# A change to a kernel

A Trainium2 kernel in Tile for eight cores. Each change is traced through the code before it is run; then its result is given, and at the end why.

## The inputs

From the reference program:

~~~python
D_MODEL = 2048
BATCH = 1
SEQ = 256
DEPTH = 1
HEAD_DIM = 128
N_HEAD_SLOTS = 8
DILATED_GROUPS = ((128, 1), (512, 4), (2048, 16))
N_GROUPS = len(DILATED_GROUPS)
ATTN_WIDTH = N_HEAD_SLOTS * HEAD_DIM
POOL_WINDOWS = (2, 4, 8, 16)
N_POOL_GROUPS = len(POOL_WINDOWS)
POOL_WIDTH = D_MODEL // 2
POOL_GROUP = POOL_WIDTH // N_POOL_GROUPS
N_BRANCHES = 2
SPLIT_SIZES = (N_GROUPS * ATTN_WIDTH,
               N_GROUPS * ATTN_WIDTH,
               N_GROUPS * ATTN_WIDTH,
               ATTN_WIDTH,
               POOL_WIDTH,
               POOL_WIDTH,
               N_BRANCHES * D_MODEL)
IN_WIDTH = sum(SPLIT_SIZES)
DEEPNORM_ALPHA = (2.0 * DEPTH) ** 0.25
DEEPNORM_BETA = (8.0 * DEPTH) ** -0.25
LN_EPS = 1e-5
NEG_INF = -1e30
kernel_name = "hybrid_dilated_attn_pool_gated_deepnorm"
_drawn_inputs = setup_float32
def setup_float32(seed: int = 0) -> dict:
    key = jax.random.key(0)
    ks = jax.random.split(key, 11)
    f32 = jnp.float32
    x = jax.random.normal(ks[0], (BATCH, SEQ, D_MODEL), f32)
    w_in = jax.random.normal(ks[1], (DEPTH, D_MODEL, IN_WIDTH), f32) * D_MODEL ** -0.5
    b_gate = jax.random.normal(ks[2], (DEPTH, N_BRANCHES * D_MODEL), f32) * 0.02
    w_pool = jax.random.normal(ks[3], (DEPTH, N_POOL_GROUPS, POOL_GROUP, POOL_GROUP), f32) * POOL_GROUP ** -0.5
    pool_scale = 1.0 + 0.02 * jax.random.normal(ks[4], (DEPTH, POOL_WIDTH), f32)
    w_proj_attn = jax.random.normal(ks[5], (DEPTH, ATTN_WIDTH, D_MODEL), f32) * ATTN_WIDTH ** -0.5 * DEEPNORM_BETA
    w_proj_pool = jax.random.normal(ks[6], (DEPTH, POOL_WIDTH, D_MODEL), f32) * POOL_WIDTH ** -0.5 * DEEPNORM_BETA
    w_out = jax.random.normal(ks[7], (DEPTH, D_MODEL, D_MODEL), f32) * D_MODEL ** -0.5 * DEEPNORM_BETA
    ln_gamma = 1.0 + 0.02 * jax.random.normal(ks[8], (DEPTH, D_MODEL), f32)
    ln_beta = 0.02 * jax.random.normal(ks[9], (DEPTH, D_MODEL), f32)
    return {"x": x, "w_in": w_in, "b_gate": b_gate, "w_pool": w_pool, "pool_scale": pool_scale,
            "w_proj_attn": w_proj_attn, "w_proj_pool": w_proj_pool, "w_out": w_out,
            "ln_gamma": ln_gamma, "ln_beta": ln_beta}
def setup_float32(seed=0):
    import zlib
    import numpy as np
    out = dict(_drawn_inputs(seed))
    spreads = {}
    factors = {'b_gate': 8.0,
     'pool_scale': 8.0,
     'w_proj_attn': 3.109,
     'ln_gamma': 2.862,
     'ln_beta': 2.783}
    for name, (base, spread) in spreads.items():
        noise = np.random.default_rng([zlib.crc32(name.encode()), seed]).standard_normal(out[name].shape)
        drawn = base * np.exp(spread * noise) if base else spread * noise
        out[name] = __import__('jax').numpy.asarray(drawn.astype(out[name].dtype))
    for name, factor in factors.items():
        out[name] = (out[name] * factor).astype(out[name].dtype)
    return out
def setup_inputs():
    return {k: jnp.asarray(v).astype(jnp.bfloat16) for k, v in setup_float32(0).items()}
~~~

## The kernel

This version passes the check below.

~~~python
import concourse.bass as bass
import concourse.tile as tile
from concourse import mybir
from concourse.libnrt import (
    TRN2_NUM_CORES_PER_NODE as NODE,
    PhysicalAddress,
    get_dma_mask_from_physical,
    logical_to_physical_core_id,
)
F32 = mybir.dt.float32
BF16 = mybir.dt.bfloat16
I32 = mybir.dt.int32
ACTF = mybir.ActivationFunctionType
ALU = mybir.AluOpType
AX = mybir.AxisListType
ET = mybir.EngineType
ALPHA = 2.0 ** 0.25
EPS = 1e-5
SCALE = 128.0 ** -0.5
ALLC = ("core_a", "core_b", "hbm")
def input_shard_spec():
    return {
        "w_pool": (None, ("core_a", "core_b"), None, "hbm"),
        "pool_scale": (None, ALLC),
        "w_proj_attn": (None, None, ALLC),
        "w_proj_pool": (None, None, ALLC),
        "w_out": (None, None, ALLC),
        "ln_gamma": (None, ALLC),
        "ln_beta": (None, ALLC),
    }
def kernel(tc, ins, outs):
    nc = tc.nc
    x, w_in, out = ins["x"], ins["w_in"], outs[0]
    wcol = w_in[0].rearrange("(k p) (n c) -> p k n c", p=128, c=256)
    with (
        tc.sbuf_pool(name="sb", bufs=1) as sb,
        tc.sbuf_pool(name="wp", bufs=4) as wp,
        tc.psum_pool(name="ps", bufs=1) as ps,
        tc.manual_schedule(engines={ET.PE, ET.SP, ET.Activation, ET.Pool, ET.DVE}),
    ):
        def S(shape, dt, name):
            return sb.tile(shape, dt, name=name)
        def P(shape, dt, tag, name):
            return ps.tile(shape, dt, name=name, tag=tag)
        mm = nc.tensor.matmul
        x_sb = [S([128, 2, 256], BF16, f"x{i}") for i in range(2)]
        xT = [S([128, 2, 256], BF16, f"xT{i}") for i in range(2)]
        xq = S([128, 128], BF16, "xq")
        xTq = S([128, 128], BF16, "xTq")
        every_q = S([128, 8, 128], BF16, "every_q")
        xo = S([128, 256], BF16, "xo")
        xTo = S([128, 256], BF16, "xTo")
        xTh = S([128, 256], BF16, "xTh")
        every_x = S([128, 8, 2, 128], BF16, "every_x")
        xTp = S([128, 8, 2, 128], BF16, "xTp")
        xres = S([128, 2, 256], BF16, "xres")
        wpool = S([128, 2, 128], BF16, "wpool")
        gam = S([128, 256], BF16, "gam")
        bet = S([128, 256], BF16, "bet")
        prm = S([128, 5], BF16, "prm")
        cmf = S([128, 2, 4, 256], BF16, "cmf")
        va = S([128, 2, 2, 128], BF16, "va")
        vb = S([128, 2, 128], BF16, "vb")
        uo = S([128, 2, 128], BF16, "uo")
        pks = S([128, 2, 256], BF16, "pks")
        every_ya = S([128, 8, 256], BF16, "every_ya")
        every_yp = S([128, 8, 256], BF16, "every_yp")
        every_m = [[S([128, 8, 128], BF16, f"every_m{j}{t}") for t in range(2)] for j in range(2)]
        every_st = [S([128, 8, 6], F32, f"every_st{t}") for t in range(2)]
        every_o = [[S([128, 2, 256], BF16, f"every_o{t}{d}") for d in range(4)] for t in range(2)]
        shared = [every_q, every_x, cmf, va, vb, uo, pks, every_ya, every_yp, *every_m[0], *every_m[1], *every_st, *every_o[0], *every_o[1]]
        ident = S([128, 128], BF16, "ident")
        ones = S([128, 512], BF16, "ones")
        nc.gpsimd.memset(ones[:], 1.0)
        nc.gpsimd.affine_select(ident[:], ones[:, 0:128], [[-1, 128]], ALU.is_equal, 0.0, base=0, channel_multiplier=1)
        def ld_x(eng, i):
            eng.dma_start(out=x_sb[i][:], in_=x[0, :, i * 256:(i + 1) * 256].rearrange("(t p) c -> p t c", p=128))
        def arms(engines):
            for arm in tc.SwitchCoreId(engines, n=4 * NODE):
                phys = [logical_to_physical_core_id(lg, arm.node_id_4 & 1, trn_type="TRN2") for lg in range(NODE)]
                lg = phys.index(arm.pa.phys)
                yield arm, phys, lg, lg % 8
        wdma = nc.sync.dma_start
        w0 = [wp.tile([128, 4, 2, 256] if i == 2 else [128, 2, 4, 256], BF16, name=("cm0", "cm1", "tm0", "cm2")[i], tag="w") for i in range(4)]
        ld_x(nc.sync, 0)
        for arm, phys, lg, rank in arms([ET.SP]):
            p_, h_ = divmod(rank, 2)
            c0, cz = h_ * 12 + p_, h_ * 8 + 36 + p_
            def static_cm(i, w):
                for kk in range(2):
                    wdma(out=w[:, kk, 0:3, :], in_=wcol[:, 2 * i + kk, c0:c0 + 9:4, :])
                wdma(out=w[:, :, 3, :], in_=wcol[:, 2 * i:2 * i + 2, cz, :])
            w = w0[0]
            wdma(out=w[:, 0, 0:3, :], in_=wcol[:, 0, c0:c0 + 9:4, :])
            wdma(out=w[:, :, 3, :], in_=wcol[:, 0:2, cz, :])
            ld_x(nc.sync, 1)
            wdma(out=xq[:], in_=x[0, h_ * 128:h_ * 128 + 128, 512 + p_ * 128:640 + p_ * 128])
            wdma(out=w[:, 1, 0:3, :], in_=wcol[:, 1, c0:c0 + 9:4, :])
            static_cm(1, w0[1])
            wdma(out=xo[:], in_=x[0, h_ * 128:h_ * 128 + 128, 1024 + p_ * 256:1280 + p_ * 256])
            for kk in (0, 2):
                for b, n in enumerate((h_ * 4 + 28 + p_, h_ * 16 + 24 + p_)):
                    wdma(out=w0[2][:, kk:kk + 2, b, :], in_=wcol[:, kk:kk + 2, n, :])
            static_cm(2, w0[3])
        pid = nc.sync.partition_id()
        pair = pid // 2
        hb = pid % 2
        wt = dict(zip((("cm", 0), ("cm", 1), ("tm", 0), ("cm", 2)), w0))
        def ld_cm(i):
            w = wt["cm", i] = wp.tile([128, 2, 4, 256], BF16, name=f"cm{i}", tag="w")
            for kk in range(2):
                wdma(out=w[:, kk, 0:3, :], in_=wcol[:, 2 * i + kk, bass.ds(hb * 12 + pair, 3, step=4), :])
                if kk == 0:
                    wdma(out=w[:, :, 3, :], in_=wcol[:, 2 * i:2 * i + 2, bass.ds(hb * 8 + 36 + pair, 1), :].rearrange("p k n c -> p k (n c)"))
        def ld_tm(i):
            w = wt["tm", i] = wp.tile([128, 4, 2, 256], BF16, name=f"tm{i}", tag="w")
            wdma(out=w[:, :, 0, :], in_=wcol[:, 4 * i:4 * i + 4, bass.ds(hb * 4 + 28 + pair, 1), :].rearrange("p k n c -> p k (n c)"))
            wdma(out=w[:, :, 1, :], in_=wcol[:, 4 * i:4 * i + 4, bass.ds(hb * 16 + 24 + pair, 1), :].rearrange("p k n c -> p k (n c)"))
        def ld_g(i):
            w = wt["g", i] = wp.tile([128, 4, 2, 256], BF16, name=f"g{i}", tag="w")
            return [
                wdma(out=w[:, :, b, :], in_=wcol[:, 4 * i:4 * i + 4, bass.ds(pid + 48 + 8 * b, 1), :].rearrange("p k n c -> p k (n c)"))
                for b in range(2)]
        def ld_p(i):
            w = wt["p", i] = S([128, 8, 256], BF16, "p1") if i == 1 else wp.tile([128, 8, 256], BF16, name=f"p{i}", tag="w")
            src = (ins["w_proj_attn"][0], ins["w_proj_pool"][0], ins["w_out"][0, 0:1024], ins["w_out"][0, 1024:2048])[i]
            v = src.rearrange("(r p) d -> p r d", p=128)
            n = 4 if i < 2 else 2
            return [wdma(out=w[:, h:h + n, :], in_=v[:, h:h + n, :]) for h in range(0, 8, n)]
        def ld_small(i):
            if i == 0:
                for a in range(2):
                    wdma(out=wpool[:, a], in_=ins["w_pool"][0, 0, a * 128:(a + 1) * 128])
                for b in range(2):
                    wdma(out=prm[:, 2 * b:2 * b + 2],
                         in_=ins["b_gate"][0, b * 2048:(b + 1) * 2048].rearrange("(h j c) -> c h j", h=8, c=128)[:, bass.ds(pid, 1), :].rearrange("c h j -> c (h j)"))
                wdma(out=prm[:, 4:5], in_=ins["pool_scale"][0].rearrange("(c a) -> c a", a=1))
            elif i == 1:
                wdma(out=xres[:], in_=x[0].rearrange("(t p) (h c) -> p t h c", p=128, h=8)[:, :, bass.ds(pid, 1), :].rearrange("p t h c -> p t (h c)"))
            else:
                return [wdma(out=gam[:], in_=ins["ln_gamma"][0].partition_broadcast(128)),
                        wdma(out=bet[:], in_=ins["ln_beta"][0].partition_broadcast(128))]
        loads = [(ld_cm, i) for i in range(3, 8)] + [(ld_tm, i) for i in range(1, 4)] + [
            (ld_g, 0), (ld_g, 1), (ld_small, 0), (ld_g, 2), (ld_g, 3), (ld_p, 0), (ld_p, 1), (ld_p, 2), (ld_small, 1), (ld_p, 3)]
        def after(dmas, insts):
            for d in dmas:
                for i in insts:
                    tc.add_manual_dep(d.ins, i.ins.name, mybir.DependencyInfo(mybir.DependencyClass.Sync, mybir.DependencyReason.DATA),
                                      reason="keep the DMA queues free for an exchange")
        def load_next():
            nxt = loads.pop(0)
            dmas = nxt[0](*nxt[1:])
            if loads and loads[0][0] is ld_small:
                load_next()
            return dmas
        vpid = nc.vector.partition_id()
        Di = [S([128, 256], I32, f"Di{b}") for b in range(2)]
        for b in range(2):
            nc.gpsimd.iota(Di[b][:], [[-1, 256]], base=b, channel_multiplier=2)
        Ei = S([128, 128], I32, "Ei")
        nc.gpsimd.iota(Ei[:], [[-1, 128]], base=0, channel_multiplier=1)
        obi = S([128, 256], I32, "obi")
        nc.gpsimd.iota(obi[:], [[1, 256]], base=1, channel_multiplier=0)
        Bi = [S([128, 256], I32, f"Bi{b}") for b in range(2)]
        for b in range(2):
            nc.gpsimd.iota(Bi[b][:], [[1, 256]], base=-128 * b, channel_multiplier=-1)
        epst = S([128, 1], F32, "epst")
        nc.gpsimd.memset(epst[:], 4 * EPS)
        w4 = S([128, 4], F32, "w4")
        for g, w in enumerate((2, 4, 8, 16)):
            nc.gpsimd.memset(w4[:, g:g + 1], float(w))
        Df = S([128, 256], F32, "Df")
        mask = S([128, 2, 512], F32, "mask")
        ge = S([128, 256], F32, "ge")
        tmpi = S([128, 128], I32, "tmpi")
        tmpf = S([128, 256], F32, "tmpf")
        wv = S([128, 1], F32, "wv")
        rc = S([128, 256], F32, "rc")
        band = [S([128, 256], BF16, f"band{b}") for b in range(2)]
        Bf = S([128, 256], F32, "Bf")
        b1 = S([128, 256], F32, "b1")
        def const_a(b):
            nc.vector.tensor_copy(Df[:], Di[b][:])
            nc.vector.tensor_scalar(tmpf[:], Df[:], 128.0, None, ALU.is_le)
            nc.vector.scalar_tensor_tensor(mask[:, b, 0:256], Df[:], 0.0, tmpf[:], ALU.is_ge, ALU.mult)
        def const_b():
            nc.vector.tensor_copy(Df[:, 0:128], Ei[:])
            nc.vector.tensor_scalar(ge[:, 0:128], Df[:, 0:128], 0.0, None, ALU.is_ge)
            for g in (1, 2):
                nc.vector.tensor_scalar(tmpi[:], Ei[:], (0, 1, 7)[g], None, ALU.bitwise_and)
                nc.vector.tensor_copy(tmpf[:, 0:128], tmpi[:])
                nc.vector.scalar_tensor_tensor(mask[:, 0, 128 + g * 128:256 + g * 128], tmpf[:, 0:128], 0.0, ge[:, 0:128], ALU.is_equal, ALU.mult)
        def const_c():
            nc.vector.tensor_copy(mask[:, 1, 256:512], mask[:, 0, 256:512])
            nc.vector.tensor_scalar(mask[:], mask[:], 1e30, -1e30, ALU.mult, ALU.add)
            nc.vector.tensor_copy(wv[:], w4[:, bass.ds(vpid // 2, 1)])
            nc.vector.tensor_copy(rc[:], obi[:])
            nc.vector.tensor_scalar(rc[:], rc[:], wv[:], None, ALU.min)
            nc.vector.reciprocal(rc[:], rc[:])
        def const_d(b):
            nc.vector.tensor_copy(Bf[:], Bi[b][:])
            nc.vector.tensor_scalar(b1[:], Bf[:], wv[:], None, ALU.is_lt)
            nc.vector.scalar_tensor_tensor(b1[:], Bf[:], 0.0, b1[:], ALU.is_ge, ALU.mult)
            nc.vector.tensor_tensor(b1[:], b1[:], rc[:], ALU.mult)
            nc.vector.scalar_tensor_tensor(band[b][:], Bf[:], 0.0, b1[:], ALU.is_equal, ALU.subtract)
        consts = [lambda: const_a(0), lambda: const_a(1), const_b, const_c, lambda: const_d(0), lambda: const_d(1)]
        with tc.collective(replica_groups=[list(range(8))], shared_outs=[t[:] for t in shared], sems=10) as cc:
            done = cc.sems[9]
            sent, sources = [], []
            def bcast(dst, src, k):
                inc = cc.remote_dma_broadcast_einops(dst, src, remote_sem=cc.sems[k], repeat="R p f -> S p R f", local_sem=done)
                sent.append(nc.gpsimd.remote_dma_broadcast_local_sem_inc)
                sources.append(src)
                cc.wait_inc(cc.sems[k], inc, acquire=[dst])
            def pair_exchange(k, plan, acquire):
                for arm in tc.SwitchCoreId([ET.Pool], n=4 * NODE):
                    phys = [logical_to_physical_core_id(lg, arm.node_id_4 & 1, trn_type="TRN2") for lg in range(NODE)]
                    lg = phys.index(arm.pa.phys)
                    moves = plan(lg % 2)
                    trs, used = [], 0
                    for to_mate, n, src, dst in moves:
                        pd = phys[lg ^ 1] if to_mate else phys[lg]
                        engines = ((1 << n) - 1) << used
                        used += n
                        assert get_dma_mask_from_physical(arm.pa.phys, pd) & engines == engines
                        pa = PhysicalAddress.from_phys(pd)
                        trs.append(bass.RemoteDMATransfer(
                            dma_engine_mask=engines, srcs=[src],
                            dsts=[bass.Dst(dst, rid=pa.rid, pnc=pa.pnc, write_sem=cc.sems[k].sem)],
                            alu_op=bass.HOSTGEN_ALU_COPY))
                    cc.remote_dma_fused(trs, local_sem=done)
                sent.append(16)
                sources.extend(src for _, _, src, _ in moves)
                cc.wait_inc(cc.sems[k], 16, acquire=acquire)
            px1 = P([128, 256], BF16, "b3", "px1k")
            pcm = [P([128, 2, 256], F32, f"b{s}", f"pcm{s}") for s in range(4)]
            po2 = [P([128, 256], F32, f"b{6 + t}", f"pout{t}") for t in range(2)]
            def xpose(i):
                px = P([128, 2, 256], BF16, "b5", f"px{i}")
                for kk in range(2):
                    for t in range(2):
                        nc.tensor.transpose(px[:, kk, t * 128:(t + 1) * 128], x_sb[i][:, t, kk * 128:(kk + 1) * 128], ident[:])
                nc.vector.tensor_copy(xT[i][:], px[:])
            px0 = [P([128, 128], BF16, f"b{4 + t}", f"px0{t}") for t in range(2)]
            def xpose0(kk, t, dst):
                nc.tensor.transpose(dst, x_sb[0][:, t, kk * 128:(kk + 1) * 128], ident[:])
            def xTk(k):
                if k < 4:
                    return xT[k // 2][:, k % 2, :]
                if k < 8:
                    return every_q[:, 2 * (k - 4):2 * (k - 4) + 2, :].rearrange("p a b -> p (a b)")
                p, kk = divmod(k - 8, 2)
                return every_x[:, 2 * p:2 * p + 2, kk, :]
            def xTt(k, t):
                return every_x[:, k // 2 * 2 - 8 + t, k % 2, :] if k >= 8 else xTk(k)[:, t * 128:(t + 1) * 128]
            def xTpar(k, par):
                if k < 4:
                    return xT[k // 2][:, k % 2, par::2]
                if k < 8:
                    return xTk(k)[:, par::2]
                return xTp[:, k - 8, par, :]
            def qshare():
                pxq = P([128, 128], BF16, "b4", "pxq")
                nc.tensor.transpose(pxq[:], xq[:], ident[:])
                nc.scalar.copy(xTq[:], pxq[:])
                bcast(every_q[:], xTq[:], 0)
            def xshare():
                pxo = P([128, 256], BF16, "b4", "pxo")
                for kk in range(2):
                    nc.tensor.transpose(pxo[:, kk * 128:(kk + 1) * 128], xo[:, kk * 128:(kk + 1) * 128], ident[:])
                nc.vector.tensor_copy(xTh[:], pxo[:])
            def xsend(mm_op):
                after([nc.vector.tensor_copy(xTo[:], xTh[:])], [mm_op])
                bcast(every_x[:].rearrange("p r k t -> p r (k t)"), xTo[:], 1)
            def run_consts(n):
                for _ in range(min(n, len(consts))):
                    consts.pop(0)()
            def warm(t, stop):
                mm(po2[t][:], ones[:, 0:128], ones[:, 0:256], start=True, stop=stop)
            for i in range(8):
                warm(i % 2, i < 6)
            nc.scalar.preload_act_table(ACTF.Exp)
            for t in range(2):
                xpose0(0, t, px0[t][:])
                (nc.scalar.copy if t else nc.vector.tensor_copy)(xT[0][:, 0, t * 128:(t + 1) * 128], px0[t][:])
            for t in range(2):
                xpose0(1, t, px1[:, t * 128:(t + 1) * 128])
            nc.vector.tensor_copy(xT[0][:, 1, :], px1[:])
            ptm = [P([128, 2, 2, 128], F32, f"b{4 + t}", f"ptm{t}") for t in range(2)]
            def tm_mm(i, ks=range(4)):
                for kk in ks:
                    k = 4 * i + kk
                    for t in range(2):
                        for b, xt in enumerate((xTpar(k, t), xTt(k, t))):
                            op = mm(ptm[t][:, b].rearrange("p a b -> p (a b)"), xt, wt["tm", i][:, kk, b],
                                    start=(k == 0 and b == 0), stop=(k == 15 and b == 1))
                return op
            for i in range(8):
                for kk in range(2):
                    if i == 0 and kk == 1:
                        qshare()
                        xpose(1)
                    if i == 1 and kk == 1:
                        xshare()
                    if i == 0 and kk == 0:
                        for t in range(2):
                            for s in range(4):
                                for h in range(2):
                                    mm(pcm[s][:, h, t * 128:(t + 1) * 128], w0[0][:, 0, s, h * 128:(h + 1) * 128], xT[0][:, 0, t * 128:(t + 1) * 128],
                                       start=(t == 0 and h == 0), stop=False)
                        continue
                    for s in range(4):
                        for h in range(2):
                            mm(pcm[s][:, h, :], wt["cm", i][:, kk, s, h * 128:(h + 1) * 128], xTk(2 * i + kk),
                               start=False, stop=(i == 7 and kk == 1 and h == 1))
                run_consts(1)
                if i >= 4:
                    for k in (2 * i, 2 * i + 1):
                        nc.scalar.copy(xTp[:, k - 8].rearrange("p b (h i) -> p b h i", h=2), xTk(k).rearrange("p h (i b) -> p b h i", b=2))
                if i < 7:
                    load_next()
                if i == 1:
                    xsend(tm_mm(0))
                    load_next()
            cms = S([128, 2, 4, 256], BF16, "cms")
            def by_parity(ap):
                return ap.rearrange("p a (i b) -> p a b i", b=2)
            after(load_next(), [(nc.vector.tensor_copy if s % 2 == 0 else nc.scalar.copy)(
                cms[:, :, s, :].rearrange("p a (b i) -> p a b i", b=2) if s in (1, 2) else cms[:, :, s, :],
                by_parity(pcm[s][:]) if s in (1, 2) else pcm[s][:]) for s in range(4)])
            pair_exchange(2, lambda h: [
                (True, 8, cms[:, 1 - h].rearrange("p a b -> p (a b)"), cmf[:, h].rearrange("p a b -> p (a b)")),
                (False, 8, cms[:, h].rearrange("p a b -> p (a b)"), cmf[:, h].rearrange("p a b -> p (a b)")),
            ], [cmf[:]])
            tm_mm(1)
            load_next()
            tm_mm(2, range(0, 2))
            sc = [P([128, 512], F32, f"b{2 + par}", f"sc{par}") for par in range(2)]
            for par in range(2):
                mm(sc[par][:, 0:256], cmf[:, 0, 0, par::2], cmf[:, 1, 0, :], start=True, stop=False)
                for g in (1, 2):
                    own = slice(par * 128, par * 128 + 128)
                    mm(sc[par][:, 128 + g * 128:256 + g * 128], cmf[:, 0, g, own], cmf[:, 1, g, own], start=False, stop=(g == 2))
            tm_mm(2, range(2, 4))
            load_next()
            tm_mm(3)
            sm = [S([128, 512], F32, f"sm{par}") for par in range(2)]
            mx = S([128, 2], F32, "mx")
            e = [S([128, 512], BF16, f"e{par}") for par in range(2)]
            den = S([128, 2], F32, "den")
            rden = S([128, 2], F32, "rden")
            def softmax(par):
                nc.vector.scalar_tensor_tensor(sm[par][:], sc[par][:], SCALE, mask[:, par, :], ALU.mult, ALU.add)
                nc.vector.tensor_reduce(mx[:, par:par + 1], sm[par][:], AX.X, ALU.max, negate=True)
                nc.scalar.activation(e[par][:], sm[par][:], ACTF.Exp, bias=mx[:, par:par + 1], accum_out=den[:, par:par + 1])
            def normalize(par):
                nc.vector.reciprocal(rden[:, par:par + 1], den[:, par:par + 1])
                nc.vector.tensor_scalar(e[par][:], e[par][:], rden[:, par:par + 1], None, ALU.mult)
            softmax(0)
            softmax(1)
            normalize(0)
            tms = [S([128, 2, 2, 128], BF16, f"tms{i}") for i in range(2)]
            tms_copies = [(nc.vector.tensor_copy if t == 0 else nc.scalar.copy)(tms[i][:, :, t, :], ptm[t][:, i]) for i in range(2) for t in range(2)]
            after(load_next()[1:], tms_copies[2:])
            def flat(ap):
                return ap.rearrange("p a b -> p (a b)")
            def plan_tm(h):
                moves = []
                for m in (True, False):
                    for i, dst in enumerate((va[:, 1], uo[:]) if h else (va[:, 0], vb[:])):
                        moves.append((m, 4, flat(tms[i][:, 1 - h if m else h]), flat(dst)))
                return moves
            pair_exchange(3, plan_tm, [va[:], vb[:], uo[:]])
            normalize(1)
            tz = S([128, 2, 256], F32, "tz")
            nc.scalar.activation(tz[:], cmf[:, :, 3, :], ACTF.Tanh, scale=0.5)
            sz = S([128, 2, 256], F32, "sz")
            nc.vector.scalar_tensor_tensor(sz[:], tz[:], 1.0, cmf[:, :, 3, :], ALU.add, ALU.mult)
            pg = [P([128, 2, 256], F32, f"b{j}", f"pg{j}") for j in range(2)]
            last_load = []
            def gate_mm(ks):
                for k in ks:
                    if k in (4, 10, 12):
                        last_load[:] = load_next()
                    for j in range(2):
                        for b in range(2):
                            mm(pg[j][:, b, :], wt["g", k // 4][:, k % 4, b, j * 128:(j + 1) * 128], xTk(k),
                               start=(k == 0 and b == 0), stop=(k == 15 and b == 1))
            gate_mm(range(0, 4))
            pt = [P([128, 3, 128], BF16, f"b{2 + par}", f"pt{par}") for par in range(2)]
            pt1 = P([128, 2, 64], F32, "b5", "pt1")
            at = S([128, 2, 3, 128], BF16, "at")
            at1 = S([128, 2, 64], BF16, "at1")
            for par in range(2):
                for g in range(3):
                    own = slice(0, 128) if g == 0 else slice(128 + g * 128, 256 + g * 128)
                    nc.tensor.transpose(pt[par][:, g, :], e[par][:, own], ident[:])
                (nc.scalar.copy if par else nc.vector.tensor_copy)(at[:, par], pt[par][:])
            for par in range(2):
                mm(pt1[:, par, :], e[par][:, 128:256], ident[:, 64:128], start=(par == 0), stop=(par == 1))
            nc.vector.tensor_copy(at1[:], pt1[:])
            hprm = S([128, 5], F32, "hprm")
            nc.vector.tensor_scalar(hprm[:], prm[:], 0.5, None, ALU.mult)
            gate_mm(range(4, 6))
            pp = P([128, 256], F32, "b4", "pp")
            mm(pp[:, 0:128], uo[:, 0, :], band[0][:, 0:128], start=True, stop=False)
            mm(pp[:, 128:256], uo[:, 1, :], band[1][:, 128:256], start=False, stop=False)
            mm(pp[:, 128:144], uo[:, 0, :], band[0][:, 128:144], start=False, stop=True)
            pk = S([128, 256], BF16, "pk")
            pk_op = nc.scalar.mul(pk[:], pp[:], -1.0)
            pair_exchange(8, lambda h: [(m, 8, pk[:], pks[:, h]) for m in (True, False)], [pks[:]])
            after(load_next(), [pk_op])
            po = P([128, 256], F32, "b5", "po")
            pov = po[:].rearrange("p (b i) -> p b i", b=2)
            mm(pov, vb[:, 0, :], at[:, :, 0, :], start=True, stop=False)
            mm(pov[:, :, 64:128], vb[:, 1, :], at1[:], start=False, stop=False)
            for g in (1, 2):
                for par in range(2):
                    mm(po[:, par * 128:par * 128 + 128], va[:, g - 1, par, :], at[:, par, g, :],
                       start=False, stop=(g == 2 and par == 1))
            ya = S([128, 256], BF16, "ya")
            def in_order(ap):
                return ap.rearrange("p (i b) -> p b i", b=2)
            nc.vector.scalar_tensor_tensor(in_order(ya[:]), pov, 0.5, in_order(sz[:, 0, :]), ALU.mult, ALU.mult)
            bcast(every_ya[:], ya[:], 4)
            gate_mm(range(6, 10))
            py = P([128, 256], F32, "b2", "py")
            for a in range(2):
                mm(py[:], wpool[:, a, :], pks[:, a, :], start=(a == 0), stop=(a == 1))
            yp = S([128, 256], BF16, "yp")
            yp_op = nc.vector.scalar_tensor_tensor(yp[:], py[:], hprm[:, 4:5], sz[:, 1, :], ALU.mult, ALU.mult)
            bcast(every_yp[:], yp[:], 5)
            gate_mm(range(10, 12))
            after(last_load, [yp_op])
            gate_mm(range(12, 16))
            assert not loads
            tg = [S([128, 2, 256], F32, f"tg{j}") for j in range(2)]
            for j in range(2):
                for b in range(2):
                    nc.scalar.activation(tg[j][:, b, :], pg[j][:, b, :], ACTF.Tanh, bias=hprm[:, 2 * b + j:2 * b + j + 1], scale=0.5)
            nc.scalar.preload_act_table(ACTF.Abs_reciprocal_sqrt)
            pa = [[P([128, 128], F32, (("b5", "b4"), ("b0", "b5"))[t][j], f"pa{j}{t}") for t in range(2)] for j in range(2)]
            pb = [[P([128, 128], F32, (("b3", "b2"), ("b1", "b3"))[t][j], f"pb{j}{t}") for t in range(2)] for j in range(2)]
            ma = [[S([128, 128], F32, f"ma{j}{t}") for t in range(2)] for j in range(2)]
            mb = [[S([128, 128], F32, f"mb{j}{t}") for t in range(2)] for j in range(2)]
            mg = [[S([128, 128], BF16, f"mg{j}{t}") for t in range(2)] for j in range(2)]
            for t in range(2):
                nc.scalar.mul(po2[t][:], xres[:, t, :], 2 * ALPHA)
            for t in range(2):
                tk = slice(t * 128, (t + 1) * 128)
                for j in range(2):
                    for r in range(8):
                        mm(pa[j][t][:], wt["p", 0][:, r, j * 128:(j + 1) * 128], every_ya[:, r, tk], start=(r == 0), stop=(r == 7))
                    nc.vector.scalar_tensor_tensor(ma[j][t][:], tg[j][:, 0, tk], 1.0, pa[j][t][:], ALU.add, ALU.mult)
                    for r in range(8):
                        mm(pb[j][t][:], wt["p", 1][:, r, j * 128:(j + 1) * 128], every_yp[:, r, tk], start=(r == 0), stop=(r == 7))
                    nc.vector.scalar_tensor_tensor(mb[j][t][:], tg[j][:, 1, tk], 1.0, pb[j][t][:], ALU.add, ALU.mult)
                    mg_op = nc.vector.tensor_tensor(mg[j][t][:], mb[j][t][:], ma[j][t][:], ALU.add)
                    if t == j == 0:
                        after(last_load[2:], [mg_op])
                    bcast(every_m[j][t][:], mg[j][t][:], (0, 1, 6, 7)[2 * t + j])
            after(ld_small(2), [mg_op])
            y = [S([128, 256], F32, f"y{t}") for t in range(2)]
            st6 = [S([128, 6], F32, f"st6{t}") for t in range(2)]
            mv = [S([128, 2], F32, f"mv{t}") for t in range(2)]
            rs = [S([128, 1], F32, f"rs{t}") for t in range(2)]
            yb = [S([128, 256], BF16, f"yb{t}") for t in range(2)]
            for t in range(2):
                for j in range(2):
                    for r in range(8):
                        row = 2 * r + j
                        mm(po2[t][:], every_m[j][t][:, r, :], wt["p", 2 + row // 8][:, row % 8, :],
                           start=False, stop=(j == 1 and r == 7))
            seen = [S([128, 1], F32, f"seen{t}") for t in range(2)]
            def stats(t):
                nc.vector.bn_stats(st6[t][:], po2[t][:])
                bcast(every_st[t][:], st6[t][:], 4 + 4 * t)
            def see_stats(t):
                nc.vector.tensor_copy(seen[t][:], st6[t][:, 0:1])
            def aggr(t):
                nc.vector.bn_aggr(mv[t][:], every_st[t][:].rearrange("p a b -> p (a b)"))
                nc.scalar.activation(rs[t][:], mv[t][:, 1:2], ACTF.Abs_reciprocal_sqrt, bias=epst[:])
            def center(t):
                nc.vector.scalar_tensor_tensor(y[t][:], po2[t][:], mv[t][:, 0:1], gam[:], ALU.subtract, ALU.mult)
            def see_rs(t):
                nc.vector.tensor_copy(seen[t][:], rs[t][:])
            def finish(t, cols=slice(0, 256)):
                dst = every_o[t][0][:, 0, cols] if rank == 0 else yb[t][:, cols]
                nc.vector.scalar_tensor_tensor(dst, y[t][:, cols], rs[t][:], bet[:, cols], ALU.mult, ALU.add)
            pieces = ((slice(0, 112), slice(112, 256)), (slice(0, 64), slice(64, 256)))
            for arm, phys, lg, rank in arms([ET.Pool, ET.DVE, ET.Activation]):
                pd = phys[lg - rank]
                d, r = divmod(rank, 2)
                pa_ = PhysicalAddress.from_phys(pd)
                def send(t, cols=slice(0, 256)):
                    if rank == 0:
                        return
                    cc.remote_dma_fused([bass.RemoteDMATransfer(
                        dma_engine_mask=get_dma_mask_from_physical(arm.pa.phys, pd), srcs=[yb[t][:, cols]],
                        dsts=[bass.Dst(every_o[t][d][:, r, cols], rid=pa_.rid, pnc=pa_.pnc, write_sem=cc.sems[4 * t + d].sem)],
                        alu_op=bass.HOSTGEN_ALU_COPY)], local_sem=done)
                    mine.append(bin(get_dma_mask_from_physical(arm.pa.phys, pd)).count("1"))
                    mine_from.append(yb[t][:, cols])
                n_sent, n_sources, mine, mine_from = len(sent), len(sources), [], []
                stats(0)
                see_stats(0)
                aggr(0)
                center(0)
                see_rs(0)
                finish(0, pieces[0][0])
                send(0, pieces[0][0])
                stats(1)
                finish(0, pieces[0][1])
                send(0, pieces[0][1])
                see_stats(1)
                aggr(1)
                center(1)
                see_rs(1)
                for cols in pieces[1]:
                    finish(1, cols)
                    send(1, cols)
                cc.wait_inc(done, sum(sent) + sum(mine), acquire_for_writing=sources + mine_from, block_collective=True)
                del sent[n_sent:], sources[n_sources:]
                if rank == 0:
                    for t in range(2):
                        for dd in range(4):
                            total = sum(bin(get_dma_mask_from_physical(phys[lg + 2 * dd + i], pd)).count("1") for i in range(2) if dd or i)
                            cc.wait_inc(cc.sems[4 * t + dd], 2 * total, acquire=[every_o[t][dd][:]])
            for arm in tc.SwitchCoreId([ET.SP, ET.Pool], n=4 * NODE):
                phys = [logical_to_physical_core_id(lg, arm.node_id_4 & 1, trn_type="TRN2") for lg in range(NODE)]
                if phys.index(arm.pa.phys) % 8 == 0:
                    for t in range(2):
                        for d in (0, 2, 1, 3):
                            (nc.gpsimd if d == 1 else nc.sync).dma_start(
                                out=out[0, t * 128:(t + 1) * 128, d * 512:(d + 1) * 512],
                                in_=every_o[t][d][:].rearrange("p a b -> p (a b)"))
~~~

## The check

Each version is built for the chip and then run in the instruction-level simulator with its race detector on. The run must end, and the outputs must be finite and agree with the reference within bounds. A version can fail by a data race, a semaphore race, a deadlock, NaN or inf, wrong values, a read of memory that it has not written, or a refusal by the build. The simulator fills memory that was never written with NaN and refuses most reads of bytes that still belong to an earlier tile. Tile gives a tile its slot at its first write; tiles of one tag take their slots in the order in which the code first writes them, while other ready work may be reordered; a deadlock over slots is found when the kernel is built.

## Change 1, to the kernel above

~~~diff
--- before.py
+++ after.py
@@ -25,8 +25,6 @@
         "w_proj_attn": (None, None, ALLC),
         "w_proj_pool": (None, None, ALLC),
         "w_out": (None, None, ALLC),
-        "ln_gamma": (None, ALLC),
-        "ln_beta": (None, ALLC),
     }
 def kernel(tc, ins, outs):
     nc = tc.nc
@@ -57,6 +55,8 @@
         wpool = S([128, 2, 128], BF16, "wpool")
         gam = S([128, 256], BF16, "gam")
         bet = S([128, 256], BF16, "bet")
+        gam3 = S([128, 512], BF16, "gam3")
+        bet3 = S([128, 512], BF16, "bet3")
         prm = S([128, 5], BF16, "prm")
         cmf = S([128, 2, 4, 256], BF16, "cmf")
         va = S([128, 2, 2, 128], BF16, "va")
@@ -68,7 +68,8 @@
         every_m = [[S([128, 8, 128], BF16, f"every_m{j}{t}") for t in range(2)] for j in range(2)]
         every_st = [S([128, 8, 6], F32, f"every_st{t}") for t in range(2)]
         every_o = [[S([128, 2, 256], BF16, f"every_o{t}{d}") for d in range(4)] for t in range(2)]
-        shared = [every_q, every_x, cmf, va, vb, uo, pks, every_ya, every_yp, *every_m[0], *every_m[1], *every_st, *every_o[0], *every_o[1]]
+        every_z = S([128, 2, 256], BF16, "every_z")
+        shared = [every_z, every_q, every_x, cmf, va, vb, uo, pks, every_ya, every_yp, *every_m[0], *every_m[1], *every_st, *every_o[0], *every_o[1]]
         ident = S([128, 128], BF16, "ident")
         ones = S([128, 512], BF16, "ones")
         nc.gpsimd.memset(ones[:], 1.0)
@@ -138,8 +139,11 @@
             elif i == 1:
                 wdma(out=xres[:], in_=x[0].rearrange("(t p) (h c) -> p t h c", p=128, h=8)[:, :, bass.ds(pid, 1), :].rearrange("p t h c -> p t (h c)"))
             else:
-                return [wdma(out=gam[:], in_=ins["ln_gamma"][0].partition_broadcast(128)),
-                        wdma(out=bet[:], in_=ins["ln_beta"][0].partition_broadcast(128))]
+                dmas = []
+                for own, far, src in ((gam, gam3, ins["ln_gamma"]), (bet, bet3, ins["ln_beta"])):
+                    dmas.append(wdma(out=own[:], in_=src[0].rearrange("(h c) -> h c", h=8)[bass.ds(pid, 1), :].rearrange("h c -> (h c)").partition_broadcast(128)))
+                    dmas.append(wdma(out=far[:], in_=src[0, 1536:2048].partition_broadcast(128)))
+                return dmas
         loads = [(ld_cm, i) for i in range(3, 8)] + [(ld_tm, i) for i in range(1, 4)] + [
             (ld_g, 0), (ld_g, 1), (ld_small, 0), (ld_g, 2), (ld_g, 3), (ld_p, 0), (ld_p, 1), (ld_p, 2), (ld_small, 1), (ld_p, 3)]
         def after(dmas, insts):
@@ -204,7 +208,7 @@
             nc.vector.tensor_tensor(b1[:], b1[:], rc[:], ALU.mult)
             nc.vector.scalar_tensor_tensor(band[b][:], Bf[:], 0.0, b1[:], ALU.is_equal, ALU.subtract)
         consts = [lambda: const_a(0), lambda: const_a(1), const_b, const_c, lambda: const_d(0), lambda: const_d(1)]
-        with tc.collective(replica_groups=[list(range(8))], shared_outs=[t[:] for t in shared], sems=10) as cc:
+        with tc.collective(replica_groups=[list(range(8))], shared_outs=[t[:] for t in shared], sems=11) as cc:
             done = cc.sems[9]
             sent, sources = [], []
             def bcast(dst, src, k):
@@ -471,6 +475,9 @@
                         row = 2 * r + j
                         mm(po2[t][:], every_m[j][t][:, r, :], wt["p", 2 + row // 8][:, row % 8, :],
                            start=False, stop=(j == 1 and r == 7))
+            mvl = S([128, 2, 2], F32, "mvl")
+            nb = S([128, 2], F32, "nb")
+            u3 = S([128, 2, 256], BF16, "u3")
             seen = [S([128, 1], F32, f"seen{t}") for t in range(2)]
             def stats(t):
                 nc.vector.bn_stats(st6[t][:], po2[t][:])
@@ -492,15 +499,17 @@
                 pd = phys[lg - rank]
                 d, r = divmod(rank, 2)
                 pa_ = PhysicalAddress.from_phys(pd)
+                def push(src, dst, k):
+                    mask = get_dma_mask_from_physical(arm.pa.phys, pd)
+                    cc.remote_dma_fused([bass.RemoteDMATransfer(
+                        dma_engine_mask=mask, srcs=[src],
+                        dsts=[bass.Dst(dst, rid=pa_.rid, pnc=pa_.pnc, write_sem=cc.sems[k].sem)],
+                        alu_op=bass.HOSTGEN_ALU_COPY)], local_sem=done)
+                    mine.append(bin(mask).count("1"))
+                    mine_from.append(src)
                 def send(t, cols=slice(0, 256)):
-                    if rank == 0:
-                        return
-                    cc.remote_dma_fused([bass.RemoteDMATransfer(
-                        dma_engine_mask=get_dma_mask_from_physical(arm.pa.phys, pd), srcs=[yb[t][:, cols]],
-                        dsts=[bass.Dst(every_o[t][d][:, r, cols], rid=pa_.rid, pnc=pa_.pnc, write_sem=cc.sems[4 * t + d].sem)],
-                        alu_op=bass.HOSTGEN_ALU_COPY)], local_sem=done)
-                    mine.append(bin(get_dma_mask_from_physical(arm.pa.phys, pd)).count("1"))
-                    mine_from.append(yb[t][:, cols])
+                    if rank:
+                        push(yb[t][:, cols], every_o[t][d][:, r, cols], 4 * t + d)
                 n_sent, n_sources, mine, mine_from = len(sent), len(sources), [], []
                 stats(0)
                 see_stats(0)
@@ -510,27 +519,47 @@
                 finish(0, pieces[0][0])
                 send(0, pieces[0][0])
                 stats(1)
+                if d == 3:
+                    nc.vector.bn_aggr(mvl[:, 0, :], st6[1][:])
+                    nc.vector.tensor_scalar(yb[1][:], po2[1][:], mvl[:, 0, 0:1], None, ALU.subtract)
+                    push(yb[1][:], every_z[:, r, :], 10)
                 finish(0, pieces[0][1])
                 send(0, pieces[0][1])
                 see_stats(1)
                 aggr(1)
-                center(1)
-                see_rs(1)
-                for cols in pieces[1]:
-                    finish(1, cols)
-                    send(1, cols)
+                if rank == 0:
+                    for i in range(2):
+                        nc.vector.bn_aggr(mvl[:, i, :], every_st[1][:, 6 + i, :])
+                if d < 3:
+                    center(1)
+                if rank == 0:
+                    nc.vector.tensor_scalar(nb[:], mvl[:, :, 0], mv[1][:, 0:1], rs[1][:], ALU.subtract, ALU.mult)
+                    finish(1)
+                    cc.wait_inc(cc.sems[10], sum(bin(get_dma_mask_from_physical(phys[lg + 6 + i], pd)).count("1") for i in range(2)), acquire=[every_z[:]])
+                    nc.scalar.activation(u3[:, 0, :], every_z[:, 0, :], ACTF.Identity, bias=nb[:, 0:1], scale=rs[1][:])
+                    nc.vector.tensor_scalar(u3[:, 1, :], every_z[:, 1, :], rs[1][:], nb[:, 1:2], ALU.mult, ALU.add)
+                    u3f = u3[:].rearrange("p a b -> p (a b)")
+                    nc.vector.tensor_tensor(u3f, u3f, gam3[:], ALU.mult)
+                    nc.vector.tensor_tensor(every_o[1][3][:].rearrange("p a b -> p (a b)"), u3f, bet3[:], ALU.add)
+                elif d < 3:
+                    see_rs(1)
+                    for cols in pieces[1]:
+                        finish(1, cols)
+                        send(1, cols)
                 cc.wait_inc(done, sum(sent) + sum(mine), acquire_for_writing=sources + mine_from, block_collective=True)
                 del sent[n_sent:], sources[n_sources:]
                 if rank == 0:
                     for t in range(2):
                         for dd in range(4):
                             total = sum(bin(get_dma_mask_from_physical(phys[lg + 2 * dd + i], pd)).count("1") for i in range(2) if dd or i)
-                            cc.wait_inc(cc.sems[4 * t + dd], 2 * total, acquire=[every_o[t][dd][:]])
+                            if t == 0 or dd < 3:
+                                cc.wait_inc(cc.sems[4 * t + dd], 2 * total, acquire=[every_o[t][dd][:] if dd else every_o[t][dd][:, 1, :]])
             for arm in tc.SwitchCoreId([ET.SP, ET.Pool], n=4 * NODE):
                 phys = [logical_to_physical_core_id(lg, arm.node_id_4 & 1, trn_type="TRN2") for lg in range(NODE)]
                 if phys.index(arm.pa.phys) % 8 == 0:
-                    for t in range(2):
-                        for d in (0, 2, 1, 3):
-                            (nc.gpsimd if d == 1 else nc.sync).dma_start(
-                                out=out[0, t * 128:(t + 1) * 128, d * 512:(d + 1) * 512],
-                                in_=every_o[t][d][:].rearrange("p a b -> p (a b)"))
+                    for t, d, a, n in ((0, 0, 0, 2), (0, 2, 0, 2), (0, 1, 0, 2), (0, 3, 0, 2),
+                                       (1, 0, 0, 1), (1, 0, 1, 1), (1, 1, 0, 2), (1, 3, 0, 2), (1, 2, 0, 2)):
+                        c = d * 512 + a * 256
+                        (nc.gpsimd if d == 1 else nc.sync).dma_start(
+                            out=out[0, t * 128:(t + 1) * 128, c:c + n * 256],
+                            in_=every_o[t][d][:, a:a + n, :].rearrange("p a b -> p (a b)"))
~~~

### Trace

1. The hunks, in the diff's order.
 - `input_shard_spec` drops `ln_gamma` and `ln_beta`, so both arrive whole, shape [1, 2048].
 - New tiles `gam3` and `bet3`, [128, 512] BF16.
 - New tile `every_z`, [128, 2, 256] BF16, put in `shared`.
 - `ld_small(2)` issues four loads in place of two.
 - `sems=11` adds semaphore 10.
 - New tiles `mvl`, `nb` and `u3`.
 - `push` is factored out of `send`.
 - Ranks 6 and 7 (d == 3) push a locally centred row block for t = 1; rank 0 finishes it into `every_o[1][3]`.
 - The wait on semaphore 7 goes, the acquire for dd = 0 narrows to `[:, 1, :]`, and the output DMAs are split.

2. Loads. `gam` takes `rearrange("(h c) -> h c", h=8)[bass.ds(pid, 1), :]`, which is 256 values at pid·256: rank 0 gets 0..255, rank 3 gets 768..1023, rank 7 gets 1792..2047. The old shard was the same 256 columns, in line with `w_out`, still sharded by `ALLC`. `gam3` takes 1536:2048, the columns of ranks 6 and 7. All four DMAs are returned, so `after(ld_small(2), [mg_op])` holds each one. Every core loads `gam3` and only rank 0 reads it. Each tile is written before use, with a source of matching length (256 or 512).

3. Is the algebra right? On ranks 6 and 7, `bn_aggr(mvl[:, 0, :], st6[1][:])` gives the mean m_l of the rank's own 256 columns, and `yb[1] = po2[1] - m_l`. Rank 0 gets the same means from `every_st[1][:, 6 + i, :]`, the six values that rank broadcast. Then `nb = (m_l - m) * rs`, and `z*rs + nb = (po2 - m_l + m_l - m)*rs = (po2 - m)*rs`. Multiplying by `gam3` and adding `bet3` gives the LayerNorm that `center` and `finish` compute. Slot i = 0 is rank 6, and `u3f` flattens as (i, column), matching `gam3`. The new roundings are bf16 ones on z, u3 and the product, each about 0.4 percent at most. They are comparable with the rounding of a bf16 output, so values stay close.

4. Operand legality. `tensor_scalar(yb[1], po2[1], mvl[:, 0, 0:1], ...)` has one PSUM tensor and a [128, 1] F32 scalar. `nb` uses two pointer scalars, `mv[1][:, 0:1]` and `rs[1]`; the Trainium skill on the Vector engine requires two such scalars to share a dtype, and both are F32. The same holds for `rs[1]` with `nb[:, 1:2]`. `mvl[:, :, 0]` is [128, 2] with step 2, matching `nb`. The ACTIVATE takes `scale` and `bias` as [128, 1] F32. Is Identity in the active table set? The Trainium skill on ScalarE says cheap functions such as identity sit in every set as filler, and that a load is placed before any activation needing one. All operands start at partition 0. The last two `tensor_tensor` calls are bf16 in SBUF, one in place at identical addresses.

5. Semaphore 10. `push` increments it by the popcount of its mask, and that many are added to `mine` for `done`. Rank 6 pushes once and rank 7 once. Rank 0 waits for `sum(... phys[lg + 6 + i] ... for i in range(2))`, exactly both popcounts, so neither push alone can meet it. Nothing else uses index 10, so no older increment can fill it. `every_z` has two disjoint slots `[:, r, :]`, r = 0 and 1, and each is written once. Its readers come after `acquire=[every_z[:]]`. There is no earlier reader, so an early push cannot hit live data.

6. Semaphore 7 and the other totals. Its earlier use is `bcast(every_m[1][1], ..., 7)`, with its own wait. Ranks 6 and 7 reach neither `finish(1)` nor `send(1)`, since the branch is `elif d < 3`, so nothing increments 7 at the end and the dropped wait matches. For t = 0, dd = 3 two pieces still go out from each rank, and `2 * total` holds. For t = 1, dd 0 to 2 the loop over `pieces[1]` still sends two pieces. Rank 0's `send` still does nothing.

7. Source reuse. On ranks 6 and 7, `yb[1]` is written once, pushed once, and never rewritten, since `finish(1)` is skipped there. `mine_from` carries it, and the final `done` wait counts it.

8. Deadlock? Rank 0 waits on semaphore 10 after its `stats(1)` broadcast is issued. Ranks 6 and 7 push right after their own `stats(1)`, needing only local `po2[1]` and `st6[1]`. Even if `bcast`'s wait for the other cores' statistics stands in Pool order, those statistics left rank 0 earlier. There is no cycle.

9. Does the output read finished bytes? Rank 0 writes `every_o[t][0][:, 0, :]` by `finish` and `every_o[1][3]` by the last `tensor_tensor`; neither is now touched by an acquire. The DMAs in the second switch read these tiles, so the ordering rests on Tile's tracked DVE write to DMA read dependency. Remote writes to `every_o[t][0]` come from rank 1 alone, into `[:, 1, :]`, which the narrowed acquire covers. The nine output entries cover columns 0..2047 for both t: for t = 1, d = 0 goes as two halves of 256, and d = 1, 3 and 2 go whole.

10. Dropped `see_rs(1)` on rank 0: `nb` and `finish(1)` read `rs[1]` directly, a tracked dependency on ScalarE's write. On d == 3, `rs[1]` has no reader. `y[1]` is unwritten there and unread. `mvl[:, 1, :]` is read only on rank 0, which writes both slots.

11. Weighing. The riskiest new access is the read of `every_o[1][3]` by the output DMA across the two switches, with no acquire beside it. The tracked write of the final `tensor_tensor` into that same tile closes it. The remote write into `every_z` is closed by the exact count on semaphore 10. No step leads to a failure, so the forecast is that the version passes. The remaining doubt is how dependencies are carried out of a switch arm, and the added bf16 roundings.

Verdict before the run: it passes the check (chance of passing: 80 in 100).

### Result

The version passed the check.

## Why change 1 passed

A near version failed with a semaphore race:

~~~text
concourse.bass_interp.WorkerRaceCondition: Worker process crashed during simulation: 1 (exit code 1)
Worker 1 raised bass_rust.SemaphoreRace: core 7 (I-10623) increments semaphore 108:collective_7_88 from 16 to 24 and is ordered neither after PE (I-39651)'s wait for it >= 16 nor after core 0 (I-10532) (incremented it to 2), core 1 (I-10532) (incremented it to 4), core 2 (I-10532) (incremented it to 6), core 4 (I-10532) (incremented it to 8), core 6 (I-10532) (incremented it to 10), core 3 (I-10532) (incremented it to 12), core 7 (I-10532) (incremented it to 14), core 5 (I-10532) (incremented it to 16), which that wait counted: on hardware it may land first and be what that wait saw instead.
~~~

From that version to this one:

~~~diff
--- before.py
+++ after.py
@@ -209,5 +209,5 @@
             nc.vector.scalar_tensor_tensor(band[b][:], Bf[:], 0.0, b1[:], ALU.is_equal, ALU.subtract)
         consts = [lambda: const_a(0), lambda: const_a(1), const_b, const_c, lambda: const_d(0), lambda: const_d(1)]
-        with tc.collective(replica_groups=[list(range(8))], shared_outs=[t[:] for t in shared], sems=10) as cc:
+        with tc.collective(replica_groups=[list(range(8))], shared_outs=[t[:] for t in shared], sems=11) as cc:
             done = cc.sems[9]
             sent, sources = [], []
@@ -523,5 +523,5 @@
                     nc.vector.bn_aggr(mvl[:, 0, :], st6[1][:])
                     nc.vector.tensor_scalar(yb[1][:], po2[1][:], mvl[:, 0, 0:1], None, ALU.subtract)
-                    push(yb[1][:], every_z[:, r, :], 7)
+                    push(yb[1][:], every_z[:, r, :], 10)
                 finish(0, pieces[0][1])
                 send(0, pieces[0][1])
@@ -536,5 +536,5 @@
                     nc.vector.tensor_scalar(nb[:], mvl[:, :, 0], mv[1][:, 0:1], rs[1][:], ALU.subtract, ALU.mult)
                     finish(1)
-                    cc.wait_inc(cc.sems[7], sum(bin(get_dma_mask_from_physical(phys[lg + 6 + i], pd)).count("1") for i in range(2)), acquire=[every_z[:]])
+                    cc.wait_inc(cc.sems[10], sum(bin(get_dma_mask_from_physical(phys[lg + 6 + i], pd)).count("1") for i in range(2)), acquire=[every_z[:]])
                     nc.scalar.activation(u3[:, 0, :], every_z[:, 0, :], ACTF.Identity, bias=nb[:, 0:1], scale=rs[1][:])
                     nc.vector.tensor_scalar(u3[:, 1, :], every_z[:, 1, :], rs[1][:], nb[:, 1:2], ALU.mult, ALU.add)
~~~

The likeliest break was the early push from ranks 6 and 7. `push(yb[1][:], every_z[:, r, :], 10)` follows `stats(1)` but precedes `aggr(1)`, so it waits for no other core's t = 1 statistics. The t = 0 ones, which `aggr(0)` reads, leave rank 0 without waiting for its t = 1 matmuls. It proves that the sender's own `po2[1]` is finished, not that rank 0's is.

The near version pushed on semaphore 7, which `bcast(every_m[j][t][:], mg[j][t][:], (0, 1, 6, 7)[2 * t + j])` already uses for t = 1, j = 1. Its message shows eight cores adding 2 each, 16 in all, then core 7 adding 8, from 16 to 24, ordered neither after PE's wait for 16 nor after the eight increments that it counted. That is likely rank 0's matmul on `every_m[1][1]` against the push. The message states the rule: the later increment may land first and be what the wait saw.

In the kernel before the change, rank 7 sent on semaphore 7 only after `aggr(1)`. That reads all eight ranks' statistics, and rank 0's follow its own matmuls. The early push loses this order.

Here `sems=11` gives the push index 10, which no earlier wait uses. Its declared total is exactly the two senders' mask popcounts, and `acquire=[every_z[:]]` makes rank 0's reads wait for that total. `every_z` has no earlier reader.

On a chip. No chip run of this version is shown, and a pass in the simulator leaves that open.

The trace in hindsight. Step 5 decided it: "Nothing else uses index 10", together with the exact two-push count. It did not say why reusing semaphore 7 would fail: the push comes before `aggr(1)`, while the sends it replaces came after. Step 6 named semaphore 7's earlier use without drawing that order.

Step 8 is imprecise in "Rank 0 waits on semaphore 10": `cc.wait_inc` without `block_collective=True` executes nothing here, and rank 0's later accesses of `every_z` wait. Its "needing only local `po2[1]` and `st6[1]`" is true of the operands alone: in VectorE's order the subtraction stands behind `aggr(0)`, which needs every core's t = 0 statistics. Those are sent before any of this, so the absence of a cycle still holds.

Step 9 rested on Tile carrying the dependency out of the switch arm. The pass settles that for this build, and settles that the added bf16 roundings stay within the check's bounds.

To carry over. When a remote push is moved ahead of a step that gathers from all cores, check whether its semaphore has an earlier wait on the receiver that only that gather kept in order, with nothing else ordering the push after that wait or after the increments it counted; an index with no earlier use removed the race here.
